# A change to a kernel

A Trainium2 kernel in Tile for eight cores. Each change is traced through the code before it is run; then its result is given, and at the end why.

## The inputs

From the reference program:

~~~python
D_MODEL = 1024
BATCH = 1
SEQ = 1024
DEPTH = 2
N_MIXERS = 2
D_TOK = 3 * D_MODEL // 4
D_MEM = D_MODEL - D_TOK
HG_EXPAND = 128
HG_HEADS = D_TOK // HG_EXPAND
HG_VDIM = D_TOK // HG_HEADS
HG_CHUNK = 64
GM_CHUNK = 128
GM_GROUPS = 6
GM_GDIM = D_TOK // GM_GROUPS
MEM_LEN = 256
MEM_HEADS = 4
MEM_HDIM = D_MEM // MEM_HEADS
D_FF = -(-8 * D_MODEL // (3 * 256)) * 256
N_A = (DEPTH + 1) // 2
N_B = DEPTH // 2
EPS = 1e-6
kernel_name = "hybrid_hgrn2_gmlp_memxattn"
_first_inputs = setup_float32
_narrow_inputs = setup_float32
~~~

The reference program's inputs, by name, type and shape, before any split over the cores:

~~~text
x: bfloat16 [1, 1024, 1024]
mem: bfloat16 [1, 256, 1024]
mix_norm: bfloat16 [2, 1024]
mem_norm: bfloat16 [2, 1024]
w_mem_kv: bfloat16 [2, 1024, 512]
w_out: bfloat16 [2, 1024, 1024]
hg_w_in: bfloat16 [1, 1024, 3328]
hg_lb: bfloat16 [3, 768]
hg_onorm: bfloat16 [1, 768]
gm_w_in: bfloat16 [1, 1024, 1792]
gm_ln_g: bfloat16 [1, 768]
gm_ln_b: bfloat16 [1, 768]
gm_ws: bfloat16 [1, 6, 128, 128]
gm_bs: bfloat16 [1, 6, 128]
ffn_norm: bfloat16 [2, 1024]
w_ffn_in: bfloat16 [2, 1024, 5632]
w_ffn_out: bfloat16 [2, 2816, 1024]
final_norm: bfloat16 [1024]
~~~

## The kernel

This version passes the check below.

~~~python
import numpy as np
import concourse.bass as bass
import concourse.tile as tile
from concourse import mybir
from concourse.replica_groups import get_cc_xor_peer_info
from concourse.libnrt import logical_to_physical_core_id, PhysicalAddress, get_dma_mask_from_physical
BF = mybir.dt.bfloat16
F32 = mybir.dt.float32
H16 = mybir.dt.float16
U16 = mybir.dt.uint16
ACTF = mybir.ActivationFunctionType
ALU = mybir.AluOpType
AX = mybir.AxisListType
P = 128
D = 1024
KO = 8
NB = 2
T = 256
HPC = 3
DT = 384
FF = 2816
FH = 1408
NFT = 11
EPS = 1e-6
CHUNKS = [(0, 3), (3, 3), (6, 3), (9, 2)]
def input_shard_spec():
    return {
        "x": (None, ("core_a", "core_b"), None),
        "w_ffn_out": (None, "hbm", None),
    }
def _tables():
    tab = np.zeros((8, 20), np.float32)
    for r in range(8):
        j = r // 2
        for i in range(4):
            for m in range(4):
                tab[r, i * 4 + m] = 1.0 if i < m < j else 0.0
            tab[r, 16 + i] = 0.0 if i < j else -1.0e4
    cst = np.zeros((P, 128 + 32), np.float32)
    cst[:, 0:128] = np.eye(P)
    return tab, cst
def _peer(arm, rank):
    base = arm.logical - arm.logical % 8
    phys = logical_to_physical_core_id(base + rank, arm.node_id_4)
    pa = PhysicalAddress.from_phys(phys, node_id=arm.node_id_4)
    return dict(pid=pa.pnc, routing_id=pa.rid, dma_engine_mask=get_dma_mask_from_physical(arm.pa.phys, phys))
def kernel(tc, ins, outs):
    nc = tc.nc
    PSUM = bass.MemoryType.PSUM
    pools = [
        tc.tile_pool(name="cst", bufs=1),
        tc.tile_pool(name="wts", bufs=1),
        tc.tile_pool(name="act", bufs=1),
        tc.tile_pool(name="wrk", bufs=2),
        tc.tile_pool(name="ps", bufs=1, space=PSUM),
    ]
    from contextlib import ExitStack
    with ExitStack() as es:
        cst, wts, act, wrk, ps = [es.enter_context(p) for p in pools]
        _body(tc, nc, ins, outs, cst, wts, act, wrk, ps)
def _body(tc, nc, ins, outs, cst, wts, act, wrk, ps):
    V, S, PE, G, SY = nc.vector, nc.scalar, nc.tensor, nc.gpsimd, nc.sync
    tab_np, _ = _tables()
    tab = nc.inline_tensor(tab_np, name="grp_tab")
    STW = 3 * 128 + 6
    st_s = act.tile([P, STW], BF, name="st_s")
    st_r = act.tile([P, 4, STW], BF, name="st_r")
    px = [act.tile([P, D], BF, name=f"px{b}") for b in range(NB)]
    rx = [[act.tile([P, D], BF, name=f"rx{e}{b}") for b in range(NB)] for e in range(2)]
    rx = rx + rx
    ls_s = [act.tile([P, 2], F32, name=f"ls_s{b}") for b in range(NB)]
    ls_r = [act.tile([P, 2], F32, name=f"ls_r{b}") for b in range(NB)]
    gat = [act.tile([P, 3, D], BF, name=f"gat{b}") for b in range(NB)]
    ident32 = cst.tile([P, P], F32, name="ident32")
    V.memset(ident32[:], 0.0)
    tri = cst.tile([P, P], F32, name="tri")
    V.memset(tri[:], 1.0)
    G.affine_select(out=ident32[:], in_=ident32[:], compare_op=ALU.not_equal, fill=1.0, base=0,
                    pattern=[[-1, P]], channel_multiplier=1)
    G.affine_select(out=tri[:], in_=tri[:], compare_op=ALU.is_ge, fill=0.0, base=0,
                    pattern=[[1, P]], channel_multiplier=-1)
    G.memset(st_r[:], 0.0)
    G.memset(gat[0][:], 0.0)
    V.memset(gat[1][:], 0.0)
    shared = [st_r[:], ls_r[0][:], ls_r[1][:], gat[0][:], gat[1][:]] + [rx[e][b][:] for e in range(2) for b in range(NB)]
    with tc.collective(replica_groups=[list(range(8))], shared_outs=shared, sems=13) as cc:
        ET = mybir.EngineType
        with tc.manual_schedule(engines={ET.PE, ET.Activation, ET.DVE, ET.Pool, ET.SP}):
            _main(tc, nc, ins, outs, cst, wts, act, wrk, ps, cc, tab,
                  st_s, st_r, px, rx, ls_s, ls_r, gat, ident32, tri)
def _main(tc, nc, ins, outs, cst, wts, act, wrk, ps, cc, tab, st_s, st_r, px, rx, ls_s, ls_r, gat, ident32, tri):
    V, S, PE, G, SY = nc.vector, nc.scalar, nc.tensor, nc.gpsimd, nc.sync
    POOL = mybir.EngineType.Pool
    sem_st, sem_g = cc.sems[0], [cc.sems[11], cc.sems[12]]
    sem_ls = [cc.sems[1], cc.sems[2]]
    sem_x = [[cc.sems[3 + 2 * e + b] for b in range(NB)] for e in range(4)]
    def bank(tag, dt=F32, name=None):
        n = 512 if dt == F32 else 1024
        return ps.tile([P, n], dt, tag=tag, bufs={"mm": 3, "acc": 4, "tr": 1}[tag], name=name or tag)
    xb = [act.tile([P, D], BF, tag=f"xf{b}", name=f"xb{b}") for b in range(NB)]
    for b in range(NB):
        SY.dma_start(out=xb[b][:], in_=ins["x"][0, b * P:(b + 1) * P, :])
    rows = cst.tile([48, P], BF, name="rows")
    for n_, name in enumerate(("mix_norm", "ffn_norm", "mem_norm")):
        S.dma_start(out=rows[16 * n_:16 * n_ + 16, :], in_=ins[name][:, :].rearrange("l (k p) -> (l k) p", p=P))
    pid = SY.snap(SY.partition_id())
    h = SY.snap(pid % 2)
    h384 = SY.snap(h * DT)
    h128 = SY.snap(h * P)
    h1408 = SY.snap(h * FH)
    w0 = ins["hg_w_in"][0]
    w1 = ins["gm_w_in"][0]
    dmas = []
    def wdma(out, in_):
        d = SY.dma_start(out=out, in_=in_)
        if len(dmas) >= 4:
            tc.add_manual_dep(d.ins, dmas[-4].ins.name,
                              mybir.DependencyInfo(mybir.DependencyClass.Sync, mybir.DependencyReason.DATA), reason="few in flight")
        dmas.append(d)
    def ko(ap):
        return ap.rearrange("(o p) n -> p o n", p=P)
    def slot(name):
        return wts.tile([P, KO * DT], BF, tag="wch", bufs=13, name=name)
    def cols_load(name, parts):
        t = slot(name)
        v = t[:].rearrange("p (o n) -> p o n", o=KO)
        for c, n, src in parts:
            m = 2 if n > P else 1
            for q in range(m):
                o = slice(q * KO // m, (q + 1) * KO // m)
                wdma(v[:, o, c:c + n], ko(src)[:, o, :])
        return v
    wf = cols_load("wf", [(0, DT, w0[:, bass.ds(h384 + 768, DT)])])
    row4 = cst.tile([4, DT], BF, name="row4")
    SY.dma_start(out=row4[0:3, :], in_=ins["hg_lb"][:, bass.ds(h384, DT)])
    SY.dma_start(out=row4[3:4, :], in_=ins["hg_onorm"][0:1, bass.ds(h384, DT)])
    wq = cols_load("wq", [(0, DT, w0[:, bass.ds(h384, DT)])])
    wv = cols_load("wv", [(0, DT, w0[:, bass.ds(h384 + 1536, DT)])])
    memb = [act.tile([P, D], BF, tag="xbn", bufs=2, name=f"memb{b}") for b in range(2)]
    for b in range(2):
        SY.dma_start(out=memb[b][:], in_=ins["mem"][0, b * P:(b + 1) * P, :])
    wm = []
    for l in range(2):
        qsrc = [(0, P, w0[:, bass.ds(h128 + 3072, P)])] if l == 0 else []
        wm.append(cols_load(f"wm{l}", qsrc + [(P, P, ins["w_mem_kv"][l][:, bass.ds(h128, P)]),
                                       (2 * P, P, ins["w_mem_kv"][l][:, bass.ds(h128 + 256, P)])]))
    wg = cols_load("wg", [(0, DT, w0[:, bass.ds(h384 + 2304, DT)])])
    tabt = cst.tile([P, 20], F32, name="tabt")
    SY.dma_start(out=tabt[:], in_=tab[bass.ds(pid, 1), :].broadcast_to([P, 20]))
    def load_wo(l):
        w = slot(f"wo{l}")
        v = w[:].rearrange("p (k n) -> p k n", k=3)
        m = wts.tile([P, D], BF, tag="wom", bufs=2, name=f"wom{l}")
        src = ins["w_out"][l, bass.ds(h384, DT), :].rearrange("(k p) n -> p k n", p=P)
        wdma(v[:, 0:2, :], src[:, 0:2, :])
        wdma(v[:, 2, :], src[:, 2, :])
        wdma(m[:], ins["w_out"][l, bass.ds(h128 + 768, P), :])
        return lambda k, c: v[:, k, c] if k < 3 else m[:, c]
    def load_ffi(l):
        r = []
        for (c0, n) in CHUNKS:
            r.append([cols_load(f"ffi{l}{c0}{gu}", [(0, n * P, ins["w_ffn_in"][l][:, bass.ds(h1408 + (gu * FF + c0 * P), n * P)])])
                      for gu in range(2)])
        return r
    def load_ffo(l):
        r = []
        for (c0, n) in CHUNKS:
            v = slot(f"ffo{l}{c0}")[:].rearrange("p (k n) -> p k n", k=3)
            for k0, k1 in ((0, 2), (2, n)):
                if k1 > k0:
                    wdma(v[:, k0:k1, :], ins["w_ffn_out"][l, (c0 + k0) * P:(c0 + k1) * P, :].rearrange("(k p) n -> p k n", p=P))
            r.append(v)
        return r
    wo0 = load_wo(0)
    lng = cst.tile([P, 2, DT], BF, name="lng")
    SY.dma_start(out=lng[:, 0, :], in_=ins["gm_ln_g"][0:1, bass.ds(h384, DT)].broadcast_to([P, DT]))
    SY.dma_start(out=lng[:, 1, :], in_=ins["gm_ln_b"][0:1, bass.ds(h384, DT)].broadcast_to([P, DT]))
    h3 = SY.snap(h * 3)
    wsr = cst.tile([P, HPC, P], BF, name="wsr")
    SY.dma_start(out=wsr[:], in_=ins["gm_ws"][0, bass.ds(h3, 3), :, :].rearrange("g t s -> t g s"))
    bsr = cst.tile([1, DT], BF, name="bsr")
    SY.dma_start(out=bsr[:], in_=ins["gm_bs"][0:1, bass.ds(h3, 3), :].rearrange("o g t -> o (g t)"))
    gfin = cst.tile([P, D], BF, name="gfin")
    SY.dma_start(out=gfin[:], in_=ins["final_norm"][0:D].unsqueeze(0).broadcast_to([P, D]))
    ffi0 = load_ffi(0)
    ffo0 = load_ffo(0)
    wv1 = cols_load("wv1", [(0, DT, w1[:, bass.ds(h384 + 768, DT)])])
    wqm1 = wts.tile([P, KO, P], BF, tag="wom", bufs=2, name="wqm1")
    wdma(wqm1[:], ko(w1[:, bass.ds(h128 + 1536, P)]))
    wu1 = cols_load("wu1", [(0, DT, w1[:, bass.ds(h384, DT)])])
    wo1 = load_wo(1)
    ffi1 = load_ffi(1)
    ffo1 = load_ffo(1)
    ident = cst.tile([P, P], BF, name="ident")
    ident16 = cst.tile([P, P], H16, name="ident16")
    mhalf = cst.tile([P, 4], F32, name="mhalf")
    V.memset(mhalf[:], -0.5)
    ones = cst.tile([P, P], BF, name="ones")
    V.memset(ones[:], 1.0)
    scT = act.tile([P, NB, HPC, P], BF, name="scT")
    V.memset(scT[:], 0.0)
    V.tensor_copy(ident[:], ident32[:])
    V.tensor_copy(ident16[:], ident32[:])
    def rsqrt(out, in_, eps, scale=1.0):
        t = wrk.tile([P, 4], F32, tag="rsq", bufs=4, name="rsq")
        n = in_.shape[-1]
        V.tensor_scalar(t[:, 0:n], in_, scale, eps, ALU.mult, ALU.add)
        G.tensor_tensor(out, t[:, 0:n], mhalf[:, 0:n], ALU.pow)
    def rms_xn(xt):
        ss = wrk.tile([P, 1], F32, tag="ss", bufs=4, name="ss")
        junk = wrk.tile([P, D], BF, tag="junk", bufs=1, name="junk")
        S.activation(junk[:], xt, ACTF.Square, accum_out=ss[:])
        r = wrk.tile([P, 1], F32, tag="rstd", bufs=4, name="rstd")
        rsqrt(r[:], ss[:], EPS, 1.0 / D)
        xn = wrk.tile([P, D], H16, tag="xn", bufs=2, name="xn")
        V.tensor_scalar(xn[:], xt, r[:], None, ALU.mult)
        return xn
    def norm_T(xn, g, out):
        for half in range(2):
            pt = bank("mm")
            for k in range(4):
                kk = half * 4 + k
                PE.matmul(pt[:, k * P:(k + 1) * P], lhsT=xn[:, kk * P:(kk + 1) * P], rhs=ident16[:], start=True, stop=True)
            V.tensor_tensor(out[:, half * 4:half * 4 + 4, :], pt[:].rearrange("p (k t) -> p k t", k=4),
                            g[:, half * 4:half * 4 + 4].unsqueeze(2).to_broadcast([P, 4, P]), ALU.mult)
    def hT_tile(b, name):
        return act.tile([P, KO, P], H16, tag=f"hT{b}", name=name)
    def mm_k(out, w, c0, n, rhs):
        for k in range(KO):
            PE.matmul(out, lhsT=w[:, k, c0:c0 + n], rhs=rhs[:, k, :], start=(k == 0), stop=(k == KO - 1))
    def send_pair(dst, src, sem):
        for arm in tc.SwitchCoreId([POOL], n=128):
            cc.remote_dma(dst, src, remote_sem=sem, **_peer(arm, (arm.logical % 8) ^ 1))
        cc.wait_inc(sem, 16, acquire=[dst])
    xn0 = [rms_xn(xb[b][:]) for b in range(NB)]
    rps = bank("tr", BF)
    PE.transpose(rps[:, 0:48], rows[:], ident[0:48, 0:48])
    cols = cst.tile([P, 48], F32, name="cols")
    V.tensor_copy(cols[:], rps[:, 0:48])
    gmix = [cols[:, 0:8], cols[:, 8:16]]
    gffn = [cols[:, 16:24], cols[:, 24:32]]
    gmem = [cols[:, 32:40], cols[:, 40:48]]
    hT = [hT_tile(b, f"hT0{b}") for b in range(NB)]
    for b in range(NB):
        norm_T(xn0[b], gmix[0], hT[b])
    def proj_T(w):
        t = [bank("acc"), bank("acc")]
        v = [t[0][:, 0:256], t[0][:, 256:512], t[1][:, 0:256]]
        for i in range(HPC):
            for b in range(NB):
                mm_k(v[i][:, b * P:(b + 1) * P], w, i * P, P, hT[b])
        return t, v
    f_ps, fv = proj_T(wf)
    r4 = bank("tr", BF)
    for k in range(3):
        PE.transpose(r4[:, 4 * k:4 * k + 4], row4[:, k * P:(k + 1) * P], ident[0:4, 0:4])
    c4 = cst.tile([P, 4, 3], F32, name="c4")
    V.tensor_copy(c4[:], r4[:, 0:12].rearrange("p (k d) -> p d k", d=4))
    hl = c4[:, 0:3, :]
    onrm = c4[:, 3, :]
    lbt = cst.tile([P, 6, 3], F32, name="lbt")
    mx = lbt[:, 0, :]
    V.tensor_tensor(mx, hl[:, 0, :], hl[:, 1, :], ALU.max)
    V.tensor_tensor(mx, mx, hl[:, 2, :], ALU.max)
    V.tensor_tensor(lbt[:, 1:4, :], hl, lbt[:, 0:1, :].to_broadcast([P, 3, 3]), ALU.subtract)
    sg = act.tile([P, HPC, T], F32, tag="sg", name="sg")
    S.activation(sg[:, 0:2, :], f_ps[0][:].rearrange("p (h t) -> p h t", h=2), ACTF.Sigmoid)
    S.activation(sg[:, 2, :], fv[2], ACTF.Sigmoid)
    S.preload_act_table_set("natural_log_exp_and_others")
    S.activation(lbt[:, 1:4, :], lbt[:, 1:4, :], ACTF.Exp)
    V.tensor_tensor(lbt[:, 4, :], lbt[:, 1, :], lbt[:, 2, :], ALU.add)
    V.tensor_tensor(lbt[:, 4, :], lbt[:, 4, :], lbt[:, 3, :], ALU.add)
    V.reciprocal(lbt[:, 4, :], lbt[:, 4, :])
    lb = cst.tile([P, 3, 3], F32, name="lb")
    V.tensor_tensor(lbt[:, 5, :], lbt[:, 1, :], lbt[:, 4, :], ALU.mult)
    V.tensor_scalar(lb[:, 0, :], lbt[:, 5, :], 1e-18, None, ALU.max)
    V.tensor_scalar(lb[:, 1, :], lbt[:, 5, :], -1.0, None, ALU.add)
    V.tensor_scalar(lb[:, 2, :], lbt[:, 5, :], -1.0, 1.0, ALU.mult, ALU.add)
    q_ps, qv = proj_T(wq)
    lf = wrk.tile([P, HPC, T], F32, tag="dd", bufs=2, name="lf")
    kT = act.tile([P, HPC, T], BF, tag="kT", name="kT")
    bb = act.tile([P, HPC, T], F32, name="bb")
    flat = lambda t: t[:].rearrange("p h t -> p (h t)")
    for i in range(HPC):
        S.activation(lf[:, i, :], sg[:, i, :], ACTF.Ln, scale=lb[:, 2, i:i + 1], bias=lb[:, 0, i:i + 1])
        G.tensor_scalar(kT[:, i, :], sg[:, i, :], -1.0, lb[:, 1, i:i + 1], ALU.add, ALU.mult)
    for i in range(HPC):
        for b in range(NB):
            c = slice(b * P, (b + 1) * P)
            V.tensor_tensor_scan(bb[:, i, c], ones[:], lf[:, i, c], 0.0, ALU.mult, ALU.add)
    qT = act.tile([P, HPC, T], BF, name="qT")
    S.activation(qT[:, 0:2, :], q_ps[0][:].rearrange("p (h t) -> p h t", h=2), ACTF.Copy)
    S.activation(qT[:, 2, :], qv[2], ACTF.Copy)
    b6 = flat(bb).rearrange("p (n t) -> p n t", t=P)
    dst_ = wrk.tile([P, HPC, T], F32, tag="dd", bufs=2, name="dst")
    V.tensor_tensor(flat(dst_).rearrange("p (n t) -> p n t", t=P), b6[:, :, P - 1:P].to_broadcast([P, 6, P]), b6, ALU.subtract)
    ek = wrk.tile([P, HPC, T], BF, tag="ee", bufs=2, name="ek")
    S.activation(ek[:], dst_[:], ACTF.Exp)
    dec = act.tile([P, HPC, NB], F32, name="dec")
    blast = bb[:].rearrange("p h (b t) -> p h b t", b=NB)[:, :, :, P - 1]
    S.activation(dec[:], blast, ACTF.Exp)
    vt = act.tile([P, NB, DT], BF, name="vt")
    def tok_proj(out, w, hTb):
        for k in range(KO):
            PE.matmul(out, lhsT=hTb[:, k, :], rhs=w[:, k, :], start=(k == 0), stop=(k == KO - 1))
    for b in range(NB):
        pv = bank("mm")
        tok_proj(pv[:, 0:DT], wv, hT[b])
        S.activation(vt[:, b, :], pv[:, 0:DT], ACTF.Copy)
    def blk(t, n, u):
        return flat(t).rearrange("p (n two u) -> p n two u", two=2, u=u)
    def lvl_sub(hh):
        nb = 768 // (2 * hh)
        d = wrk.tile([P, HPC, T], F32, tag="dd", bufs=2, name=f"d{hh}")
        bv, dv = blk(bb, nb, hh), blk(d, nb, hh)
        ref = bv[:, :, 0, hh - 1:hh].to_broadcast([P, nb, hh])
        G.tensor_tensor(dv[:, :, 0, :], ref, bv[:, :, 0, :], ALU.subtract)
        V.tensor_tensor(dv[:, :, 1, :], bv[:, :, 1, :], ref, ALU.subtract)
        e = wrk.tile([P, HPC, T], BF, tag="ee", bufs=2, name=f"e{hh}")
        S.activation(e[:], d[:], ACTF.Exp)
        return e
    def lvl_mul(hh, e):
        nb = 768 // (2 * hh)
        o = act.tile([P, HPC, T], BF, tag=f"x{hh}", name=f"x{hh}")
        ev, ov, kv, qv_ = blk(e, nb, hh), blk(o, nb, hh), blk(kT, nb, hh), blk(qT, nb, hh)
        V.tensor_tensor(ov[:, :, 0, :], ev[:, :, 0, :], kv[:, :, 0, :], ALU.mult)
        V.tensor_tensor(ov[:, :, 1, :], ev[:, :, 1, :], qv_[:, :, 1, :], ALU.mult)
        return o
    kst = act.tile([P, HPC, T], BF, tag="x16", name="kst")
    V.tensor_tensor(kst[:], ek[:], kT[:], ALU.mult)
    e64 = lvl_sub(64)
    ltot = act.tile([P, HPC], F32, name="ltot")
    V.tensor_tensor(ltot[:], blast[:, :, 0], blast[:, :, 1], ALU.add)
    V.tensor_copy(st_s[:, 384:387], ltot[:])
    V.tensor_tensor(st_s[:, 387:390], ltot[:], st_s[:, 384:387], ALU.subtract)
    mraw = act.tile([P, KO, 256], H16, tag="m0", name="mraw")
    def mem_norm_T(b):
        xn = rms_xn(memb[b][:])
        for half in range(2):
            pt = bank("mm")
            for k in range(4):
                kk = half * 4 + k
                PE.matmul(pt[:, k * P:(k + 1) * P], lhsT=xn[:, kk * P:(kk + 1) * P], rhs=ident16[:], start=True, stop=True)
            S.activation(mraw[:, half * 4:half * 4 + 4, b * P:(b + 1) * P], pt[:].rearrange("p (k t) -> p k t", k=4), ACTF.Copy)
    kps = bank("tr", BF)
    for b in range(NB):
        for i in range(HPC):
            PE.transpose(kps[:, (b * HPC + i) * P:(b * HPC + i + 1) * P], kst[:, i, b * P:(b + 1) * P], ident[:])
    ktk = act.tile([P, NB, HPC, P], BF, tag="kb", name="ktk")
    V.tensor_copy(ktk[:].rearrange("p b h k -> p (b h k)"), kps[:, 0:768])
    mem_norm_T(0)
    Sps = [bank("acc"), bank("acc")]
    for b in range(NB):
        for i in range(HPC):
            PE.matmul(Sps[b][:, i * P:(i + 1) * P], lhsT=ktk[:, b, i, :], rhs=vt[:, b, i * P:(i + 1) * P], start=True, stop=True)
    SA = act.tile([P, HPC, P], F32, tag="vg0", name="SA")
    S.activation(SA[:], Sps[0][:, 0:384].rearrange("p (h v) -> p h v", h=3), ACTF.Copy)
    for i in range(HPC):
        V.scalar_tensor_tensor(st_s[:, i * P:(i + 1) * P], SA[:, i, :], dec[:, i, 1:2], Sps[1][:, i * P:(i + 1) * P], ALU.mult, ALU.add)
    for arm in tc.SwitchCoreId([POOL], n=128):
        r = arm.logical % 8
        for xr_ in (2, 4, 6):
            cc.remote_dma(st_r[:, r // 2, :], st_s[:], remote_sem=sem_st, **_peer(arm, r ^ xr_))
        tot = sum(bin(_peer(arm, r ^ xr_)["dma_engine_mask"]).count("1") for xr_ in (2, 4, 6))
        assert tot == 32, tot
    cc.wait_inc(sem_st, 32, acquire=[st_r[:]])
    mem_norm_T(1)
    kM, vM = [], []
    def mem_kv(l):
        mT = act.tile([P, KO, 256], H16, tag="m1", name=f"mT{l}")
        for k in range(KO):
            V.tensor_scalar(mT[:, k, :], mraw[:, k, :], gmem[l][:, k:k + 1], None, ALU.mult)
        pk = bank("mm")
        mm_k(pk[:, 0:256], wm[l], P, P, mT)
        for mt in range(2):
            for k in range(KO):
                PE.matmul(pk[:, 256 + mt * P:256 + (mt + 1) * P], lhsT=mT[:, k, mt * P:(mt + 1) * P], rhs=wm[l][:, k, 256:384],
                          start=(k == 0), stop=(k == KO - 1))
        kk = act.tile([P, 2, 256], H16, name=f"kM{l}")
        vv = act.tile([P, 2, P], H16, name=f"vM{l}")
        G.memset(kk[:], 0.0)
        for hh in range(2):
            S.activation(kk[64 * hh:64 * hh + 64, hh, :], pk[64 * hh:64 * hh + 64, 0:256], ACTF.Copy)
        S.activation(vv[:], pk[:, 256:512].rearrange("p (a d) -> p a d", a=2), ACTF.Copy)
        kM.append(kk)
        vM.append(vv)
    x64 = lvl_mul(64, e64)
    e32 = lvl_sub(32)
    pq = bank("mm")
    for b in range(NB):
        mm_k(pq[:, b * P:(b + 1) * P], wm[0], 0, P, hT[b])
    qm0 = act.tile([P, T], H16, name="qm0")
    S.activation(qm0[:], pq[:, 0:256], ACTF.Copy)
    x32 = lvl_mul(32, e32)
    mem_kv(0)
    e16 = lvl_sub(16)
    x16 = lvl_mul(16, e16)
    db = wrk.tile([P, HPC, T], F32, tag="dd", bufs=2, name="db")
    b48 = flat(bb).rearrange("p (n t) -> p n t", t=16)
    d48 = flat(db).rearrange("p (n t) -> p n t", t=16)
    V.tensor_tensor(d48, b48, b48[:, :, 7:8].to_broadcast([P, 48, 16]), ALU.subtract)
    V.tensor_scalar(db[:], db[:], 80.0, -80.0, ALU.min, ALU.max)
    e1 = wrk.tile([P, HPC, T], BF, tag="ee", bufs=2, name="e1")
    e2 = wrk.tile([P, HPC, T], BF, tag="ee", bufs=2, name="e2")
    S.activation(e1[:], db[:], ACTF.Exp)
    S.activation(e2[:], db[:], ACTF.Exp, scale=-1.0)
    qb = act.tile([P, HPC, T], BF, name="qb")
    kb = act.tile([P, HPC, T], BF, tag="kb", name="kb")
    V.tensor_tensor(qb[:], e1[:], qT[:], ALU.mult)
    V.tensor_tensor(kb[:], e2[:], kT[:], ALU.mult)
    eq = wrk.tile([P, HPC, T], BF, tag="ee", bufs=2, name="eq")
    S.activation(eq[:], bb[:], ACTF.Exp)
    qst = act.tile([P, HPC, T], BF, name="qst")
    V.tensor_tensor(qst[:], eq[:], qT[:], ALU.mult)
    mbig = cst.tile([P, 32], F32, name="mbig")
    mdia = cst.tile([P, 32], F32, name="mdia")
    for b4 in range(4):
        G.tensor_copy(mdia[32 * b4:32 * b4 + 32, :], tri[32 * b4:32 * b4 + 32, 32 * b4:32 * b4 + 32])
    G.memset(mbig[:], 0.0)
    s16 = cst.tile([P, 1], F32, name="s16")
    V.reduce_sum(s16[:], ident32[:].rearrange("p (a b c) -> p a b c", a=4, b=2)[:, :, 0, :], axis=AX.XY)
    G.tensor_copy(mbig[:, 16:32], s16[:].to_broadcast([P, 16]))
    n16 = cst.tile([P, 1], F32, name="n16")
    V.tensor_scalar(n16[:], s16[:], -1.0, 1.0, ALU.mult, ALU.add)
    G.tensor_scalar(mdia[:, 16:32], mdia[:, 16:32], n16[:], None, ALU.mult)
    mdu = cst.tile([P, 32], mybir.dt.int32, name="mdu")
    V.tensor_copy(mdu[:], mdia[:])
    def scores(b):
        pa = bank("mm")
        pbc = bank("mm")
        t0 = b * P
        for i in range(HPC):
            c = i * P
            PE.matmul(pa[0:64, c + 64:c + 128], lhsT=x64[:, i, t0:t0 + 64], rhs=x64[:, i, t0 + 64:t0 + 128], start=True, stop=True)
        for i in range(HPC):
            c = i * P
            for u in range(2):
                o = 64 * u
                PE.matmul(pa[o:o + 32, c + o + 32:c + o + 64], lhsT=x32[:, i, t0 + o:t0 + o + 32],
                          rhs=x32[:, i, t0 + o + 32:t0 + o + 64], start=True, stop=True)
        for i in range(HPC):
            for u in range(4):
                o = 32 * u
                PE.matmul(pbc[o:o + 32, i * 32:i * 32 + 32], lhsT=x16[:, i, t0 + o:t0 + o + 32],
                          rhs=x16[:, i, t0 + o:t0 + o + 32], start=True, stop=True, tile_position=(0, o))
                PE.matmul(pbc[o:o + 32, 128 + i * 32:128 + i * 32 + 32], lhsT=kb[:, i, t0 + o:t0 + o + 32],
                          rhs=qb[:, i, t0 + o:t0 + o + 32], start=True, stop=True, tile_position=(0, o))
        pa3 = pa[:, 0:384].rearrange("p (h t) -> p h t", h=3)
        V.tensor_copy(scT[0:64, b, :, 64:128], pa3[0:64, :, 64:128])
        V.tensor_copy(scT[0:32, b, :, 32:64], pa3[0:32, :, 32:64])
        V.tensor_copy(scT[64:96, b, :, 96:128], pa3[64:96, :, 96:128])
        dd = wrk.tile([P, HPC, 32], F32, tag="dcomp", bufs=2, name="dcomp")
        V.tensor_tensor(dd[:], pbc[:, 0:96].rearrange("p (h t) -> p h t", h=3), mbig[:].unsqueeze(1).to_broadcast([P, 3, 32]), ALU.mult)
        V.copy_predicated(dd[:], mdu[:].unsqueeze(1).to_broadcast([P, 3, 32]), pbc[:, 128:224].rearrange("p (h t) -> p h t", h=3))
        for u in range(4):
            o = 32 * u
            G.tensor_copy(scT[o:o + 32, b, :, o:o + 32], dd[o:o + 32, :, :])
    def attn_a(l, qmb):
        pscore = bank("mm")
        PE.matmul(pscore[:], lhsT=qmb, rhs=kM[l][:].rearrange("p h m -> p (h m)"), start=True, stop=True)
        s3 = pscore[:].rearrange("p (h m) -> p h m", h=2)
        nm = wrk.tile([P, 4], F32, tag="nm", bufs=2, name="nm")
        V.tensor_reduce(nm[:, 0:2], s3, axis=AX.X, op=ALU.max)
        V.tensor_scalar(nm[:, 0:2], nm[:, 0:2], -0.125, None, ALU.mult)
        pr = wrk.tile([P, 2, 256], H16, tag="pr", bufs=2, name="pr")
        for hh in range(2):
            S.activation(pr[:, hh, :], s3[:, hh, :], ACTF.Exp, scale=0.125, bias=nm[:, hh:hh + 1], accum_out=nm[:, 2 + hh:3 + hh])
        V.reciprocal(nm[:, 2:4], nm[:, 2:4])
        for hh in range(2):
            V.tensor_scalar(pr[:, hh, :], pr[:, hh, :], nm[:, 2 + hh:3 + hh], None, ALU.mult)
        return pr
    def attn_b(l, pr, out):
        pT = bank("tr", H16)
        for hh in range(2):
            for mt in range(2):
                PE.transpose(pT[:, (hh * 2 + mt) * P:(hh * 2 + mt + 1) * P], pr[:, hh, mt * P:(mt + 1) * P], ident16[:])
        prT = wrk.tile([P, 4, P], H16, tag="prT", bufs=2, name="prT")
        V.tensor_copy(prT[:].rearrange("p a t -> p (a t)"), pT[:, 0:512])
        po = bank("mm")
        for hh in range(2):
            for mt in range(2):
                PE.matmul(po[64 * hh:64 * hh + 64, 0:P], lhsT=vM[l][:, mt, 64 * hh:64 * hh + 64], rhs=prT[:, hh * 2 + mt, :],
                          start=(mt == 0), stop=(mt == 1))
        S.activation(out, po[:, 0:P], ACTF.Copy)
    hd = [act.tile([P, 4, P], BF, tag=f"hd{b}", name=f"hd0{b}") for b in range(NB)]
    pr0 = attn_a(0, qm0[:, 0:P])
    pr1 = attn_a(0, qm0[:, P:2 * P])
    scores(0)
    attn_b(0, pr0, hd[0][:, 3, :])
    scores(1)
    attn_b(0, pr1, hd[1][:, 3, :])
    ldt = act.tile([P, 4, HPC], F32, name="ldt")
    V.tensor_tensor(ldt[:], st_r[:, :, 384:387], st_r[:, :, 387:390], ALU.add)
    wl = act.tile([P, HPC, 4], F32, name="wl")
    for i in range(3):
        tmp = wrk.tile([P, HPC, 4], F32, tag="wltmp", bufs=2, name="wltmp")
        V.tensor_tensor(tmp[:], ldt[:].rearrange("p m h -> p h m"), tabt[:, i * 4:i * 4 + 4].unsqueeze(1).to_broadcast([P, 3, 4]), ALU.mult)
        V.tensor_reduce(wl[:, :, i], tmp[:], axis=AX.X, op=ALU.add)
    V.tensor_tensor(wl[:, :, 0:3], wl[:, :, 0:3], tabt[:, 16:19].unsqueeze(1).to_broadcast([P, 3, 3]), ALU.add)
    S.activation(wl[:, :, 0:3], wl[:, :, 0:3], ACTF.Exp)
    gate = []
    for b in range(NB):
        pg = bank("acc")
        tok_proj(pg[:, 0:DT], wg, hT[b])
        if b == 0:
            S.preload_act_table_set("silu_and_others")
        gt = act.tile([P, DT], BF, tag=f"uT{b}", name=f"gate{b}")
        S.activation(gt[:], pg[:, 0:DT], ACTF.Silu)
        gate.append(gt)
    Sin = act.tile([P, HPC, P], F32, tag="vg1", name="Sin")
    SinB = act.tile([P, NB, HPC, P], BF, name="SinB")
    for i in range(HPC):
        V.tensor_scalar(Sin[:, i, :], st_r[:, 0, i * P:(i + 1) * P], wl[:, i, 0:1], None, ALU.mult)
        V.scalar_tensor_tensor(Sin[:, i, :], st_r[:, 1, i * P:(i + 1) * P], wl[:, i, 1:2], Sin[:, i, :], ALU.mult, ALU.add)
        V.scalar_tensor_tensor(Sin[:, i, :], st_r[:, 2, i * P:(i + 1) * P], wl[:, i, 2:3], Sin[:, i, :], ALU.mult, ALU.add)
    V.tensor_copy(SinB[:, 0], Sin[:])
    for i in range(HPC):
        V.scalar_tensor_tensor(SinB[:, 1, i, :], Sin[:, i, :], dec[:, i, 0:1], SA[:, i, :], ALU.mult, ALU.add)
    def hg_out(b):
        po = bank("acc")
        for i in range(HPC):
            o = po[:, i * P:(i + 1) * P]
            PE.matmul(o, lhsT=scT[:, b, i, :], rhs=vt[:, b, i * P:(i + 1) * P], start=True, stop=False)
            PE.matmul(o, lhsT=qst[:, i, b * P:(b + 1) * P], rhs=SinB[:, b, i, :], start=False, stop=True)
        sq = wrk.tile([P, DT], F32, tag="sq", bufs=2, name="sq")
        S.activation(sq[:], po[:, 0:DT], ACTF.Square)
        ss = wrk.tile([P, 3], F32, tag="ss3", bufs=2, name="ss3")
        V.tensor_reduce(ss[:], sq[:].rearrange("p (h v) -> p h v", h=3), axis=AX.X, op=ALU.add)
        r3 = wrk.tile([P, 3], F32, tag="r3", bufs=2, name="r3")
        rsqrt(r3[:], ss[:], EPS, 1.0 / P)
        og = wrk.tile([P, DT], BF, tag="og", bufs=2, name="og")
        for i in range(HPC):
            c = slice(i * P, (i + 1) * P)
            V.scalar_tensor_tensor(og[:, c], po[:, c], r3[:, i:i + 1], gate[b][:, c], ALU.mult, ALU.mult)
        return og
    def hg_outT(b, og):
        pT = bank("tr", BF)
        for i in range(HPC):
            PE.transpose(pT[:, i * P:(i + 1) * P], og[:, i * P:(i + 1) * P], ident[:])
        V.tensor_tensor(hd[b][:, 0:3, :], pT[:, 0:384].rearrange("p (h t) -> p h t", h=3),
                        onrm.unsqueeze(2).to_broadcast([P, 3, P]), ALU.mult)
    xr = [act.tile([P, D], F32, name=f"xr{b}") for b in range(NB)]
    def reduce_pair(e, b, mms, res_in):
        for half in range(2):
            acc = bank("acc")
            mms(acc, half)
            sl_ = slice(half * 512, half * 512 + 512)
            S.activation(px[b][:, sl_], acc[:], ACTF.Copy)
            V.tensor_tensor(xr[b][:, sl_], res_in[:, sl_], acc[:], ALU.add)
        send_pair(rx[e][b][:], px[b][:], sem_x[e][b])
    def out_proj(e, b, w, hdb, res):
        def mms(acc, half):
            for k in range(4):
                PE.matmul(acc[:], lhsT=hdb[:, k, :], rhs=w(k, slice(half * 512, half * 512 + 512)),
                          start=(k == 0), stop=(k == 3))
        reduce_pair(e, b, mms, res)
    def absorb(e, b):
        t = act.tile([P, D], BF, tag="xbn", bufs=2, name=f"xn{e}{b}")
        V.tensor_tensor(t[:], xr[b][:], rx[e][b][:], ALU.add)
        xn = rms_xn(t[:])
        G.tensor_tensor(xr[b][:], xr[b][:], rx[e][b][:], ALU.add)
        return xn
    def ffn_in(l, b, hTb, ffi):
        aT = act.tile([P, 16, P], BF, tag=f"m{b}", name=f"aT{l}{b}")
        tiles = [(ci, c0, j) for ci, (c0, n) in enumerate(CHUNKS) for j in range(n)]
        for p0 in range(0, NFT, 2):
            pr_ = tiles[p0:p0 + 2]
            n = len(pr_)
            pt = bank("mm")
            for u, (ci, c0, j) in enumerate(pr_):
                for gu in range(2):
                    mm_k(pt[:, gu * 256 + u * P:gu * 256 + (u + 1) * P], ffi[ci][gu], j * P, P, hTb)
            sgt = wrk.tile([P, 256], BF, tag="sgt", bufs=3, name="sgt")
            S.activation(sgt[:, 0:n * P], pt[:, 0:n * P], ACTF.Silu)
            V.tensor_tensor(aT[:, p0:p0 + n, :], sgt[:, 0:n * P].rearrange("p (u t) -> p u t", u=n),
                            pt[:, 256:256 + n * P].rearrange("p (u t) -> p u t", u=n), ALU.mult)
        return aT
    def ffn_out(l, e, b, aT, ffo):
        def mms(acc, half):
            for ci, (c0, n) in enumerate(CHUNKS):
                for j in range(n):
                    c = c0 + j
                    PE.matmul(acc[:], lhsT=aT[:, c, :], rhs=ffo[ci][:, j, half * 512:half * 512 + 512],
                              start=(c == 0), stop=(c == NFT - 1))
        reduce_pair(e, b, mms, xr[b])
    def pre_norm(e, b, g, name):
        hTb = hT_tile(b, name)
        norm_T(absorb(e, b), g, hTb)
        return hTb
    og0 = hg_out(0)
    og1 = hg_out(1)
    hg_outT(0, og0)
    out_proj(0, 0, wo0, hd[0], xb[0])
    hg_outT(1, og1)
    out_proj(0, 1, wo0, hd[1], xb[1])
    mem_kv(1)
    wsp = bank("tr", BF)
    for g in range(HPC):
        PE.transpose(wsp[:, g * P:(g + 1) * P], wsr[:, g, :], ident[:])
    wsT = cst.tile([P, HPC, P], BF, name="wsT")
    V.tensor_tensor(wsT[:], wsp[:, 0:384].rearrange("p (g t) -> p g t", g=3), tri[:].unsqueeze(1).to_broadcast([P, 3, P]), ALU.mult)
    hA = pre_norm(0, 0, gffn[0], "hf00")
    aA = ffn_in(0, 0, hA, ffi0)
    hB = pre_norm(0, 1, gffn[0], "hf01")
    ffn_out(0, 1, 0, aA, ffo0)
    aB = ffn_in(0, 1, hB, ffi0)
    ffn_out(0, 1, 1, aB, ffo0)
    hd1 = [act.tile([P, 4, P], BF, tag=f"hd{b}", name=f"hd1{b}") for b in range(NB)]
    def mix1(b, hTb):
        pv = bank("acc")
        tok_proj(pv[:, 0:DT], wv1, hTb)
        vg = act.tile([P, DT], F32, tag=f"vg{b}", name=f"vg{b}")
        S.activation(vg[:], pv[:, 0:DT], ACTF.Gelu)
        st6 = wrk.tile([P, 6], F32, tag="st6", bufs=2, name="st6")
        V.bn_stats(st6[:], vg[:])
        V.bn_aggr(ls_s[b][:], st6[:])
        send_pair(ls_r[b][:], ls_s[b][:], sem_ls[b])
        pu = bank("acc")
        mm_k(pu[:, 384:512], wqm1, 0, P, hTb)
        qmb = act.tile([P, P], H16, name=f"qm1{b}")
        V.tensor_copy(qmb[:], pu[:, 384:512])
        for i in range(HPC):
            mm_k(pu[:, i * P:(i + 1) * P], wu1, i * P, P, hTb)
        uT = act.tile([P, HPC, P], BF, tag=f"uT{b}", name=f"uT{b}")
        S.activation(uT[:], pu[:, 0:384].rearrange("p (h t) -> p h t", h=3), ACTF.Gelu)
        pr = attn_a(1, qmb[:])
        sm = wrk.tile([P, 4], F32, tag="sm", bufs=2, name="sm")
        V.tensor_tensor(sm[:, 0:2], ls_s[b][:], ls_r[b][:], ALU.add)
        V.tensor_tensor(sm[:, 2:3], ls_s[b][:, 0:1], ls_r[b][:, 0:1], ALU.subtract)
        V.tensor_scalar(sm[:, 0:2], sm[:, 0:2], 0.5, None, ALU.mult)
        V.tensor_tensor(sm[:, 3:4], sm[:, 2:3], sm[:, 2:3], ALU.mult)
        V.scalar_tensor_tensor(sm[:, 1:2], sm[:, 3:4], 0.25, sm[:, 1:2], ALU.mult, ALU.add)
        rsqrt(sm[:, 3:4], sm[:, 1:2], EPS)
        vc = wrk.tile([P, DT], F32, tag="sq", bufs=2, name="vc")
        V.scalar_tensor_tensor(vc[:], vg[:], sm[:, 0:1], lng[:, 0, :], ALU.subtract, ALU.mult)
        vn = wrk.tile([P, DT], BF, tag="og", bufs=2, name="vn")
        V.scalar_tensor_tensor(vn[:], vc[:], sm[:, 3:4], lng[:, 1, :], ALU.mult, ALU.add)
        attn_b(1, pr, hd1[b][:, 3, :])
        psv = bank("mm")
        for g in range(HPC):
            o = psv[:, g * P:(g + 1) * P]
            PE.matmul(o, lhsT=vn[:, g * P:(g + 1) * P], rhs=wsT[:, g, :], start=True, stop=False)
            PE.matmul(o, lhsT=ones[0:1, :], rhs=bsr[:, g * P:(g + 1) * P], start=False, stop=True)
        V.tensor_tensor(hd1[b][:, 0:3, :], uT[:], psv[:, 0:384].rearrange("p (g t) -> p g t", g=3), ALU.mult)
    hA = pre_norm(1, 0, gmix[1], "hm0")
    mix1(0, hA)
    out_proj(2, 0, wo1, hd1[0], xr[0])
    hB = pre_norm(1, 1, gmix[1], "hm1")
    mix1(1, hB)
    out_proj(2, 1, wo1, hd1[1], xr[1])
    S.preload_act_table_set("silu_and_others")
    hA = pre_norm(2, 0, gffn[1], "hf10")
    aA = ffn_in(1, 0, hA, ffi1)
    hB = pre_norm(2, 1, gffn[1], "hf11")
    ffn_out(1, 3, 0, aA, ffo1)
    def finish(b):
        fin = act.tile([P, D], BF, tag=f"xf{b}", name=f"fin{b}")
        V.tensor_tensor(xr[b][:], xr[b][:], rx[3][b][:], ALU.add)
        ss = wrk.tile([P, 1], F32, tag="ss", bufs=4, name="ss")
        junk = wrk.tile([P, D], BF, tag="junk", bufs=1, name="junk")
        S.activation(junk[:], xr[b][:], ACTF.Square, accum_out=ss[:])
        r = wrk.tile([P, 1], F32, tag="rstd", bufs=4, name="rstd")
        rsqrt(r[:], ss[:], EPS, 1.0 / D)
        V.scalar_tensor_tensor(fin[:], xr[b][:], r[:], gfin[:], ALU.mult, ALU.mult)
        for arm in tc.SwitchCoreId([POOL], n=128):
            r = arm.logical % 8
            if r >= 2 and r % 2 == b:
                cc.remote_dma(gat[b][:, r // 2 - 1, :], fin[:], remote_sem=sem_g[b], **_peer(arm, 0))
            elif r == 0:
                base = arm.logical
                tot = 0
                for q in range(2 + b, 8, 2):
                    sp = logical_to_physical_core_id(base + q, arm.node_id_4)
                    tot += bin(get_dma_mask_from_physical(sp, arm.pa.phys)).count("1")
                cc.wait_inc(sem_g[b], tot, acquire=[gat[b][:]])
        SY.dma_start(out=outs[0][0, b * P:(b + 1) * P, :], in_=fin[:])
        for j in range(3):
            SY.dma_start(out=outs[0][0, (2 * j + 2 + b) * P:(2 * j + 3 + b) * P, :], in_=gat[b][:, j, :])
    aB = ffn_in(1, 1, hB, ffi1)
    finish(0)
    ffn_out(1, 3, 1, aB, ffo1)
    finish(1)
~~~

## The check

Each version is built for the chip and then run in the instruction-level simulator with its race detector on. The run must end, and the outputs must be finite and agree with the reference within bounds. A version can fail by a data race, a semaphore race, a deadlock, NaN or inf, wrong values, a read of memory that it has not written, or a refusal by the build. The simulator fills memory that was never written with NaN and refuses most reads of bytes that still belong to an earlier tile. Tile gives a tile its slot at its first write; tiles of one tag take their slots in the order in which the code first writes them, while other ready work may be reordered; a deadlock over slots is found when the kernel is built.

## Change 1, to the kernel above

~~~diff
--- before.py
+++ after.py
@@ -85,7 +85,7 @@
     shared = [st_r[:], ls_r[0][:], ls_r[1][:], gat[0][:], gat[1][:]] + [rx[e][b][:] for e in range(2) for b in range(NB)]
     with tc.collective(replica_groups=[list(range(8))], shared_outs=shared, sems=13) as cc:
         ET = mybir.EngineType
-        with tc.manual_schedule(engines={ET.PE, ET.Activation, ET.DVE, ET.Pool, ET.SP}):
+        with tc.manual_schedule(engines={ET.PE, ET.SP}):
             _main(tc, nc, ins, outs, cst, wts, act, wrk, ps, cc, tab,
                   st_s, st_r, px, rx, ls_s, ls_r, gat, ident32, tri)
 def _main(tc, nc, ins, outs, cst, wts, act, wrk, ps, cc, tab, st_s, st_r, px, rx, ls_s, ls_r, gat, ident32, tri):
@@ -560,7 +560,7 @@
         xn = rms_xn(t[:])
         G.tensor_tensor(xr[b][:], xr[b][:], rx[e][b][:], ALU.add)
         return xn
-    def ffn_in(l, b, hTb, ffi):
+    def ffn_in(l, b, hTb, ffi, hooks={}):
         aT = act.tile([P, 16, P], BF, tag=f"m{b}", name=f"aT{l}{b}")
         tiles = [(ci, c0, j) for ci, (c0, n) in enumerate(CHUNKS) for j in range(n)]
         for p0 in range(0, NFT, 2):
@@ -574,6 +574,8 @@
             S.activation(sgt[:, 0:n * P], pt[:, 0:n * P], ACTF.Silu)
             V.tensor_tensor(aT[:, p0:p0 + n, :], sgt[:, 0:n * P].rearrange("p (u t) -> p u t", u=n),
                             pt[:, 256:256 + n * P].rearrange("p (u t) -> p u t", u=n), ALU.mult)
+            if p0 // 2 in hooks:
+                hooks[p0 // 2]()
         return aT
     def ffn_out(l, e, b, aT, ffo):
         def mms(acc, half):
@@ -583,30 +585,30 @@
                     PE.matmul(acc[:], lhsT=aT[:, c, :], rhs=ffo[ci][:, j, half * 512:half * 512 + 512],
                               start=(c == 0), stop=(c == NFT - 1))
         reduce_pair(e, b, mms, xr[b])
-    def pre_norm(e, b, g, name):
-        hTb = hT_tile(b, name)
-        norm_T(absorb(e, b), g, hTb)
-        return hTb
+    hTn = {}
+    def pre_norm(e, b, g):
+        hTn[b] = hT_tile(b, f"hn{e}{b}")
+        norm_T(absorb(e, b), g, hTn[b])
     og0 = hg_out(0)
     og1 = hg_out(1)
     hg_outT(0, og0)
     out_proj(0, 0, wo0, hd[0], xb[0])
     hg_outT(1, og1)
     out_proj(0, 1, wo0, hd[1], xb[1])
-    mem_kv(1)
     wsp = bank("tr", BF)
     for g in range(HPC):
         PE.transpose(wsp[:, g * P:(g + 1) * P], wsr[:, g, :], ident[:])
     wsT = cst.tile([P, HPC, P], BF, name="wsT")
     V.tensor_tensor(wsT[:], wsp[:, 0:384].rearrange("p (g t) -> p g t", g=3), tri[:].unsqueeze(1).to_broadcast([P, 3, P]), ALU.mult)
-    hA = pre_norm(0, 0, gffn[0], "hf00")
-    aA = ffn_in(0, 0, hA, ffi0)
-    hB = pre_norm(0, 1, gffn[0], "hf01")
+    pre_norm(0, 0, gffn[0])
+    aA = ffn_in(0, 0, hTn[0], ffi0, {2: lambda: pre_norm(0, 1, gffn[0])})
     ffn_out(0, 1, 0, aA, ffo0)
-    aB = ffn_in(0, 1, hB, ffi0)
+    aB = ffn_in(0, 1, hTn[1], ffi0, {4: lambda: pre_norm(1, 0, gmix[1])})
     ffn_out(0, 1, 1, aB, ffo0)
     hd1 = [act.tile([P, 4, P], BF, tag=f"hd{b}", name=f"hd1{b}") for b in range(NB)]
-    def mix1(b, hTb):
+    st1 = {}
+    def mix1_v(b):
+        hTb = hTn[b]
         pv = bank("acc")
         tok_proj(pv[:, 0:DT], wv1, hTb)
         vg = act.tile([P, DT], F32, tag=f"vg{b}", name=f"vg{b}")
@@ -619,11 +621,16 @@
         mm_k(pu[:, 384:512], wqm1, 0, P, hTb)
         qmb = act.tile([P, P], H16, name=f"qm1{b}")
         V.tensor_copy(qmb[:], pu[:, 384:512])
-        for i in range(HPC):
-            mm_k(pu[:, i * P:(i + 1) * P], wu1, i * P, P, hTb)
+        st1[b] = (vg, pu, qmb)
+    def mix1_u(b):
+        vg, pu, qmb = st1[b]
+        for i in range(HPC):
+            mm_k(pu[:, i * P:(i + 1) * P], wu1, i * P, P, hTn[b])
         uT = act.tile([P, HPC, P], BF, tag=f"uT{b}", name=f"uT{b}")
         S.activation(uT[:], pu[:, 0:384].rearrange("p (h t) -> p h t", h=3), ACTF.Gelu)
-        pr = attn_a(1, qmb[:])
+        st1[b] = (vg, uT, qmb)
+    def mix1_ln(b):
+        vg = st1[b][0]
         sm = wrk.tile([P, 4], F32, tag="sm", bufs=2, name="sm")
         V.tensor_tensor(sm[:, 0:2], ls_s[b][:], ls_r[b][:], ALU.add)
         V.tensor_tensor(sm[:, 2:3], ls_s[b][:, 0:1], ls_r[b][:, 0:1], ALU.subtract)
@@ -635,23 +642,34 @@
         V.scalar_tensor_tensor(vc[:], vg[:], sm[:, 0:1], lng[:, 0, :], ALU.subtract, ALU.mult)
         vn = wrk.tile([P, DT], BF, tag="og", bufs=2, name="vn")
         V.scalar_tensor_tensor(vn[:], vc[:], sm[:, 3:4], lng[:, 1, :], ALU.mult, ALU.add)
-        attn_b(1, pr, hd1[b][:, 3, :])
+        return vn
+    def mix1_sp(b, vn):
+        uT = st1[b][1]
         psv = bank("mm")
         for g in range(HPC):
             o = psv[:, g * P:(g + 1) * P]
             PE.matmul(o, lhsT=vn[:, g * P:(g + 1) * P], rhs=wsT[:, g, :], start=True, stop=False)
             PE.matmul(o, lhsT=ones[0:1, :], rhs=bsr[:, g * P:(g + 1) * P], start=False, stop=True)
         V.tensor_tensor(hd1[b][:, 0:3, :], uT[:], psv[:, 0:384].rearrange("p (g t) -> p g t", g=3), ALU.mult)
-    hA = pre_norm(1, 0, gmix[1], "hm0")
-    mix1(0, hA)
+    mix1_v(0)
+    mix1_u(0)
+    vn0 = mix1_ln(0)
+    mem_kv(1)
+    prA = attn_a(1, st1[0][2][:])
+    pre_norm(1, 1, gmix[1])
+    mix1_v(1)
+    mix1_sp(0, vn0)
+    attn_b(1, prA, hd1[0][:, 3, :])
     out_proj(2, 0, wo1, hd1[0], xr[0])
-    hB = pre_norm(1, 1, gmix[1], "hm1")
-    mix1(1, hB)
+    mix1_u(1)
+    vn1 = mix1_ln(1)
+    prB = attn_a(1, st1[1][2][:])
+    mix1_sp(1, vn1)
+    attn_b(1, prB, hd1[1][:, 3, :])
     out_proj(2, 1, wo1, hd1[1], xr[1])
     S.preload_act_table_set("silu_and_others")
-    hA = pre_norm(2, 0, gffn[1], "hf10")
-    aA = ffn_in(1, 0, hA, ffi1)
-    hB = pre_norm(2, 1, gffn[1], "hf11")
+    pre_norm(2, 0, gffn[1])
+    aA = ffn_in(1, 0, hTn[0], ffi1, {2: lambda: pre_norm(2, 1, gffn[1])})
     ffn_out(1, 3, 0, aA, ffo1)
     def finish(b):
         fin = act.tile([P, D], BF, tag=f"xf{b}", name=f"fin{b}")
@@ -676,7 +694,7 @@
         SY.dma_start(out=outs[0][0, b * P:(b + 1) * P, :], in_=fin[:])
         for j in range(3):
             SY.dma_start(out=outs[0][0, (2 * j + 2 + b) * P:(2 * j + 3 + b) * P, :], in_=gat[b][:, j, :])
-    aB = ffn_in(1, 1, hB, ffi1)
+    aB = ffn_in(1, 1, hTn[1], ffi1)
     finish(0)
     ffn_out(1, 3, 1, aB, ffo1)
     finish(1)
~~~

### Trace

1. Hunks in order.
 - `manual_schedule(engines={ET.PE, ET.SP})`: Activation, DVE and Pool leave the hand order; PE and SP keep it.
 - `ffn_in(..., hooks={})`: a callback after pair `p0 // 2`, once that pair's write to `aT` (act tag `m{b}`) has been issued.
 - `pre_norm` stores its tile in `hTn[b]` (tags `hT0`, `hT1`).
 - `mem_kv(1)` leaves its place after `out_proj(0, 1, ...)`; it touches `mraw`, tag `m1`, a `mm` bank, `kM1` and `vM1`.
 - Layer-0 FFN: `pre_norm(0, 1)` at hook 2, `pre_norm(1, 0)` at hook 4.
 - `mix1` is cut into `mix1_v`, `mix1_u`, `mix1_ln`, `mix1_sp`, with dict `st1`.
 - The new mixer sequence has `mem_kv(1)` after `mix1_ln(0)`.
 - Second FFN: `pre_norm(2, 1)` at hook 2; `ffn_in(1, 1, hTn[1], ffi1)`.

2. Engine set. Do reordered ACT, DVE and Pool instructions lose data ordering? Their operands are tiles, whose accesses are tracked, and the remote waits name their memory: `cc.wait_inc(sem, 16, acquire=[dst])`. A reader of `rx[e][b]` therefore depends on the acquire. What remains is slots: PE must follow code order, so an instruction on any engine that cannot obtain a slot blocks every PE instruction depending on it and everything later on PE.

3. Hooks and names. `range(0, NFT, 2)` gives p0 = 0, 2, 4, 6, 8, 10, hence indices 0 to 5. Hook 2 fires after p0 = 4, hook 4 after p0 = 8; both exist. `hTn[1]` is set by hook 2 of `ffn_in(0, 0)` before `ffn_in(0, 1, hTn[1], ...)` evaluates its argument. `hTn[0]` is replaced in hook 4 of `ffn_in(0, 1)`, whose own argument is the `hT1` tile. The older `hT0` tile was last read by `ffn_in(0, 0)`, already passed on PE. No stale name here.

4. Exchange buffers. `rx = rx + rx` makes `rx[2]` the same tiles as `rx[0]`. Can a peer's send 2 land on an unread `rx[0][1]`? The peer's `out_proj(2, 1)` needs its `absorb(1, 1)`, which needs this core's send (1,1). That send carries `px[1]` from `ffn_out(0, 1, 1)`, whose `mms` output is issued after `absorb(0, 1)`; the matmuls consume `aT01`, computed from `hTn[1]`, which `absorb(0, 1)` produced. The second reader, `G.tensor_tensor(xr[b][:], ...)`, is not in that matmul chain. It precedes the `xr` update in the same `reduce_pair`; the send itself depends on `px`. Tile sees `rx[0][1]` as one tile, but a peer's write is ordered only through the exchange. This stays a narrow possibility, not a certainty.

5. PSUM. `mix1_v(0)` takes two `acc` banks, and `pu` is held until `mix1_u(0)` evacuates it. Between `mix1_v(1)` and `mix1_u(1)`, `pu` of b=1 is held while `out_proj(2, 0)` takes two more: at most pv, pu, acc, acc = 4 of 4. `tr` has one bank, used only by `attn_b` there. In `pu`, columns 384:512 are one complete group, read by the `qmb` copy, before the `start=True` matmuls on columns 0:384; clearing bits leaves that data intact, as the Trainium skill's PSUM page says. Closed.

6. Tags `m0` and `m1`, pool act with bufs=1. The users of `m0`:
   `mraw = act.tile([P, KO, 256], H16, tag="m0", name="mraw")`, and
   `aT = act.tile([P, 16, P], BF, tag=f"m{b}", ...)` with b=0, so `aT00` and `aT10`.
   Each is 4096 bytes per partition, in one shared slot. The users of `m1`: `mT0`, `aT01`, `mT1`, `aT11`; after the change first writes come in the order mT0, aT01, mT1, aT11.

7. Who reads `mraw` last? `V.tensor_scalar(mT[:, k, :], mraw[:, k, :], gmem[l][:, k:k + 1], None, ALU.mult)` in `mem_kv(l)`, for l=0 and l=1, k=0 to 7. Formerly `mem_kv(1)` stood before `ffn_in(0, 0)`, so `mraw` was finished with before `aT00` was written. Now the l=1 reads stand after `mix1_ln(0)`, while `ffn_in(0, 0)` writes `aT00` far earlier. Can `aT00` get a slot? The slot is freed only when every accessor of `mraw` has run, so its first write (p0 = 0) needs the eight l=1 multiplies to be complete.

8. Could DVE, now free to be reordered, run those eight multiplies early? They write `mT1`, tag `m1`, whose first write comes after `aT01`'s and needs `aT01` released. `aT01` is written in `ffn_in(0, 1)` and read by `ffn_out(0, 1, 1, aB, ffo0)`. On PE, in fixed order, both come after `ffn_out(0, 1, 0, aA, ffo0)`, whose `lhsT=aT[:, c, :]` is `aT00`, c = 0 to 10.

9. The chain, link by link: aT00's first write waits for `mraw` to be released; that waits for the mT1 multiplies; these wait for aT01's release; that waits for `ffn_out(0, 1, 1)`; in PE order that stands behind `ffn_out(0, 1, 0)`; that reads `aT00`. The chain returns to its start. PE meanwhile fills pairs 0, 1, 2 into the three `mm` banks and finds none free for the next, because the DVE multiply reading each bank into `aT00` has no slot. These links shut the loop, whatever priority DVE, ACT and Pool are given: no alternative slot exists with bufs=1 on both tags.

10. Might the old bytes be read instead, giving a stale-data fault? Tile gives the slot at the first write and releases after all accessors, so `aT00` cannot take it while `mraw` has readers left; the outcome is waiting rather than overwriting. Remaining moved pieces: `vM1` and `kM1` are produced by `mem_kv(1)` before `attn_a(1, ...)`; `vg0` and `uT0` have distinct tags; `vn0` and `vn1` fit the two `og` slots.

11. Ranking. The narrow rx question of step 4 could appear only at run time. The slot cycle through `m0` and `m1` is present on every schedule and is met while slots are assigned at build time. The forecast is a deadlock reported by the build.

Verdict before the run: it deadlocks (chance of passing: 3 in 100).

### Result

The version deadlocked.

~~~text
concourse.bass_interp.DeadlockException: Deadlock detected!
Tile wv1_226 (needed by I-227, InstDMACopy from kernel.py::115) is waiting for a slot of tag 'wch' of pool 'wts' (bufs=13); all of that tag's slots are held by ffi000_191, ffi001_194, ffi030_197, ffi031_200, ffi060_203, ffi061_206, ffi090_209, ffi091_212, ffo00_215, ffo03_218, ffo06_221, ffo09_224, wm1_169.
Tile aT00_1631 (needed by I-1667, InstTensorTensor from kernel.py::575) is waiting for a slot of tag 'm0' of pool 'act' (bufs=1); all of that tag's slots are held by mraw_511.
Tile mm_1753 (needed by I-1754, InstMatmult from kernel.py::223) is waiting for a slot of tag 'mm' (without tag= or offset=, a tile's tag is its name) of pool 'ps' (bufs=3); all of that tag's slots are held by mm_1632, mm_1668, mm_1704.
If the tiles on a line above must be live at the same time, raise bufs= for their tag or give some of them another tag.
Core 0, ins I-228, InstDMACopy from kernel.py::115 deadlocked waiting for instruction I-227, InstDMACopy from kernel.py::115 to start in instruction I-228
Core 0, ins I-230, InstDMACopy from kernel.py::115 deadlocked waiting for instruction I-228, InstDMACopy from kernel.py::115 to start in instruction I-230
Core 0, ins I-237, InstDMACopy from kernel.py::115 deadlocked waiting for instruction I-230, InstDMACopy from kernels/tile
~~~

## Trying a fix

Step 9 found this loop. The message's `aT00_1631` waits for tag `m0`, held by `mraw_511`; `mm_1753` waits behind it for the three `mm` banks. The moved `mem_kv(1)` is at fault: the last `mraw` reads must precede the first `aT00` write, so the call returns there.

~~~diff
--- before.py
+++ after.py
@@ -596,4 +596,5 @@
     hg_outT(1, og1)
     out_proj(0, 1, wo0, hd[1], xb[1])
+    mem_kv(1)
     wsp = bank("tr", BF)
     for g in range(HPC):
@@ -655,5 +656,4 @@
     mix1_u(0)
     vn0 = mix1_ln(0)
-    mem_kv(1)
     prA = attn_a(1, st1[0][2][:])
     pre_norm(1, 1, gmix[1])
~~~

With `mem_kv(1)` ahead of `ffn_in(0, 0)`, `mraw` and `mT1` finish before `aT00` and `aT01` need `m0` and `m1`, and `wm1` frees its `wch` slot for `wv1`. No space is added, and the split mixer needs at most four `acc` banks. The remaining risk is that Pool, no longer in hand order, puts a send ahead of the last read of an `rx` tile; the send becomes ready much later, so a pass is likely. Chance of passing: 82 in 100.

The patched version passed the check.

The run confirms that placing `mem_kv(1)` before `ffn_in(0, 0)` ends the deadlock and that the rest of the change passes; the patched version was not run on a chip. The patch cures the fault. It gives up only the late place of `mem_kv(1)`, between `mix1_ln(0)` and `attn_a(1, ...)`. Directly after `pre_norm(0, 0, gffn[0])` is another place before the first write of `aT00`, untried.

## Why change 1 failed

The rule comes from the check's statement: a tile takes its slot at its first write, in code order within its tag. With bufs=1 the earlier tile must first be released, after its last reader. Before the change, `mem_kv(1)` stood ahead of the first FFN, so its reads of `mraw` and its `mT1` were over before either `aT` tile was written.

On a chip. The build stops while the instructions are being ordered, so no program exists and nothing reaches a chip.

The trace in hindsight. The forecast of the trace was right, by the true cause; steps 6 to 9 decided it.

Step 4 is false in "This stays a narrow possibility". The `G.tensor_tensor` add of `rx[0][1]` into `xr[1]` precedes the `xr` update of `reduce_pair`. `absorb(1, 1)` reads that `xr`, and `mix1_v(1)` then sends `ls_s[1]`. The peer's `mix1_ln(1)` needs it before its `out_proj(2, 1)`, so the read is ordered before that send.

The question belonged to `rx[1]`, which is also `rx[3]`. The peer's send 3 needs this core's send 2, which carries `px` and does not depend on the Pool add of `rx[1][b]` into `xr[b]`. That add rests on Pool's order, which the hand order no longer fixes. The patched version passed the race detector with the order the build chose.

The trace also did not look at tag `wch`, where the late `mem_kv(1)` keeps `wm1`. The wait of `wv1` in the message follows from the loop and is no second one: the eight `ffi0` tiles would free their slots after `ffn_in(0, 1)`, which the loop keeps from running.

To carry over. When a change moves a block later, list the tiles it reads last and the tags it writes first, and check whether a tile written in between shares a tag with either and could find all of that tag's slots held; here, with both `m0` and `m1` shared, freeing DVE's order does not break the cycle while PE stays in code order.
